# A change to a kernel

A Trainium2 kernel in raw Bass. Each change is traced through the code before it is run; then its result is given, and at the end why.

## The inputs

From the reference program:

~~~python
D_MODEL = 1024
BATCH = 1
SEQ = 512
DEPTH = 1
GDN_HEADS = 4
GDN_HEAD_DIM = 128
GDN_WIDTH = GDN_HEADS * GDN_HEAD_DIM
CONV_WIDTH = 4
GDN_CHUNK = 64
DSA_HEADS = 4
DSA_HEAD_DIM = 128
DSA_WIDTH = DSA_HEADS * DSA_HEAD_DIM
Q_RANK = 256
KV_RANK = 256
IDX_HEADS = 16
IDX_DIM = 64
IDX_TOPK_MAX = 256
Q_BLOCK = 128
REL_BUCKETS = 32
REL_MAX_DIST = 1024
PEER_HEADS = 8
PEER_KEYS = 128
PEER_EXPERTS = PEER_KEYS * PEER_KEYS
PEER_KEY_DIM = 256
PEER_TOPK = 16
PEER_BLOCK = 128
MIX_WIDTH = GDN_WIDTH + DSA_WIDTH
IN_SPLIT_SIZES = (GDN_WIDTH, GDN_WIDTH, GDN_WIDTH, GDN_WIDTH, GDN_HEADS, GDN_HEADS,
                  Q_RANK, KV_RANK, IDX_DIM, IDX_HEADS)
IN_WIDTH = sum(IN_SPLIT_SIZES)
EPS = 1e-6
F32 = jnp.float32
kernel_name = "hybrid_gdn_dsa_peer_block"
_drawn_inputs = setup_inputs
def setup_inputs(seed: int = 0) -> dict:
    key = jax.random.key(seed)
    ks = jax.random.split(key, 24)
    nrm = lambda k, shape, s: jax.random.normal(k, shape, F32) * s
    gain = lambda k, shape: 1.0 + 0.02 * jax.random.normal(k, shape, F32)
    dt = jnp.exp(jax.random.uniform(ks[4], (DEPTH, GDN_HEADS), F32, math.log(1e-3), math.log(1e-1)))
    return {
        "x": nrm(ks[0], (BATCH, SEQ, D_MODEL), 1.0),
        "ln1_g": gain(ks[1], (DEPTH, D_MODEL)),
        "w_in": nrm(ks[2], (DEPTH, D_MODEL, IN_WIDTH), D_MODEL ** -0.5),
        "conv_w": nrm(ks[3], (DEPTH, CONV_WIDTH, 3 * GDN_WIDTH), CONV_WIDTH ** -0.5),
        "a_log": jnp.log(jax.random.uniform(ks[5], (DEPTH, GDN_HEADS), F32, 1.0, 16.0)),
        "dt_bias": dt + jnp.log(-jnp.expm1(-dt)),
        "gdn_norm_g": gain(ks[6], (DEPTH, GDN_HEAD_DIM)),
        "q_norm_g": gain(ks[7], (DEPTH, Q_RANK)),
        "kv_norm_g": gain(ks[8], (DEPTH, KV_RANK)),
        "w_q_up": nrm(ks[9], (DEPTH, Q_RANK, DSA_WIDTH), Q_RANK ** -0.5),
        "w_qidx_up": nrm(ks[10], (DEPTH, Q_RANK, IDX_HEADS * IDX_DIM), Q_RANK ** -0.5),
        "w_kv_up": nrm(ks[11], (DEPTH, KV_RANK, 2 * DSA_WIDTH), KV_RANK ** -0.5),
        "idx_ln_g": gain(ks[12], (DEPTH, IDX_DIM)),
        "idx_ln_b": nrm(ks[13], (DEPTH, IDX_DIM), 0.02),
        "w_out": nrm(ks[14], (DEPTH, MIX_WIDTH, D_MODEL), MIX_WIDTH ** -0.5),
        "ln2_g": gain(ks[15], (DEPTH, D_MODEL)),
        "peer_w_query": nrm(ks[16], (DEPTH, D_MODEL, PEER_HEADS * PEER_KEY_DIM), D_MODEL ** -0.5),
        "peer_sub_keys_1": nrm(ks[17], (DEPTH, PEER_HEADS, PEER_KEYS, PEER_KEY_DIM // 2), (PEER_KEY_DIM // 2) ** -0.5),
        "peer_sub_keys_2": nrm(ks[18], (DEPTH, PEER_HEADS, PEER_KEYS, PEER_KEY_DIM // 2), (PEER_KEY_DIM // 2) ** -0.5),
        "peer_u": nrm(ks[19], (DEPTH, PEER_EXPERTS, D_MODEL), D_MODEL ** -0.5),
        "peer_v": nrm(ks[20], (DEPTH, PEER_EXPERTS, D_MODEL), PEER_HEADS ** -0.5),
        "rel_bias": nrm(ks[21], (REL_BUCKETS, DSA_HEADS), 0.5),
        "final_g": gain(ks[22], (D_MODEL,)),
    }
def setup_inputs(seed=0):
    import zlib
    import numpy as np
    out = dict(_drawn_inputs(seed))
    spreads = {}
    factors = {'gdn_norm_g': 21.178,
     'q_norm_g': 3.041,
     'kv_norm_g': 5.239,
     'idx_ln_g': 3.426,
     'idx_ln_b': 3.719,
     'final_g': 7.969,
     'ln2_g': 7.972}
    for name, (base, spread) in spreads.items():
        noise = np.random.default_rng([zlib.crc32(name.encode()), seed]).standard_normal(out[name].shape)
        drawn = base * np.exp(spread * noise) if base else spread * noise
        out[name] = __import__('jax').numpy.asarray(drawn.astype(out[name].dtype))
    for name, factor in factors.items():
        out[name] = (out[name] * factor).astype(out[name].dtype)
    return out
~~~

## The kernel

This version passes the check below. Parts that the changes do not touch are left out, as marked.

~~~python
from contextlib import ExitStack
import math
import numpy as np
import concourse.bass as bass
from concourse import mybir
F32 = mybir.dt.float32
F32R = mybir.dt.float32r
U32 = mybir.dt.uint32
BF16 = mybir.dt.bfloat16
F16 = mybir.dt.float16
GATE_SCALE = 2.0 ** 15
ACT = mybir.ActivationFunctionType
# ... lines 13 to 15 left out
T = 512
NB = T // P
D = 1024
DC = D // P
# ... lines 20 to 32 left out
PAD = CONV - 1
OWN = NB - 1
EARLY_DOTS = 104
DENSE = NB - 1
# ... lines 37 to 39 left out
NPROJ = 21
# ... lines 41 to 53 left out
def constants():
# ... lines 55 to 72 left out
    for level in range(LEVELS):
        w = 1 << level
        low = lambda r, c: (r // (2 * w) == c // (2 * w)) & (r // w % 2 == 1) & (c // w % 2 == 0)
        if level == 0:
            chunk[:, K_M0] = low(r, c)
        chunk[:, K_MT + level] = low(c, r)
# ... lines 79 to 94 left out
class Tables:
# ... lines 96 to 98 left out
        self.bank = [outer.enter_context(nc.psum_tensor(f"bank{i}", [P, T], F32)) for i in range(6)]
# ... lines 100 to 114 left out
    def per_block(self, k):
        return self.chunk(k).unsqueeze(1).to_broadcast([P, NB, CHUNK])
def blocks(ap):
    return ap.rearrange("p (b c) -> p b c", b=NB)
def in_stage(t, a, x, proj, conv, hi, lo, x_hi, x_lo, sq, spare, parts):
# ... lines 120 to 123 left out
    (gains_in, ones_in, rest_in, w_high, w_low, summed, stored, high, low, rough_high, rough_low, squared,
     paired, added, rooted, inverted, normed) = (t.sem("in_" + k) for k in (
         "gains_in", "ones_in", "rest_in", "w_high", "w_low", "summed", "stored", "high", "low", "rough_high",
# ... lines 127 to 132 left out
    slots = [proj[:, NPROJ - DC + c, PAD:PAD + T] for c in range(DC)]
# ... lines 134 to 138 left out
    bank = lambda i: t.bank[i % 4]
    with nc.Block() as block:
# ... lines 141 to 155 left out
        def _(act):
# ... lines 157 to 165 left out
            def highs(cs):
                for c in cs:
                    act.wait_ge(normed, c + 1)
                    f(hi[:, c, :], slots[c], ACT.Copy).then_inc(high, 1)
# ... lines 170 to 220 left out
        def _(dve):
# ... lines 222 to 228 left out
            def norms(cs):
                for c in cs:
                    stt(slots[c], x[:, c, :], weight(c), inv, ALU.mult, ALU.mult).then_inc(normed, 1)
# ... lines 232 to 278 left out
        def _(pool):
            for c in range(DC):
                pool.wait_ge(high, c + 1)
                nc.gpsimd.tensor_tensor(lo[:, c, :], slots[c], hi[:, c, :].bitcast(F32), ALU.subtract).then_inc(low, 1)
        @block.tensor
        def _(pe):
            mm = nc.tensor.matmul
            for i in range(NPROJ):
# ... lines 287 to 291 left out
                highs, lows, high_made, low_made = (x_hi, x_lo, rough_high, rough_low) if i < LEAD else (hi, lo, high, low)
# ... lines 293 to 321 left out
class Tail:
    OUT, LEAD, N = DC, 4, DC + 2 * PH
    def __init__(self, t, x, mix, hi, lo, x_hi, x_lo, qy, raw, whi, wlo, inv, w_out, w_query, u, u_hi, u_lo, ahead):
# ... lines 325 to 330 left out
        (self.w_high, self.w_low, self.w_low_first, self.summed, self.delta_high, self.delta_low, self.unit_low,
         self.out_stored, self.x_high, self.x_low, self.squared, self.acc, self.added, self.rooted, self.inverted,
         self.normed, self.high, self.low, self.q_stored) = (t.sem("tail_" + k) for k in (
             "w_high", "w_low", "w_low_first", "summed", "delta_high", "delta_low", "unit_low",
             "out_stored", "x_high", "x_low", "squared", "acc", "added", "rooted", "inverted",
             "normed", "high", "low", "q_stored"))
# ... lines 337 to 433 left out
    def gpsimd(self, pool):
# ... lines 435 to 443 left out
        for c in range(DC):
            pool.wait_ge(self.high, c + 1)
            tt(self.lo[:, c, :], self.y[:, c, :], self.hi[:, c, :].bitcast(F32), ALU.subtract).then_inc(self.low, 1)
    def products(self, pe, i, cs):
        mm, s, bank = self.t.nc.tensor.matmul, i % 2, self.bank(i)
        if cs[0] == 0:
            pe.wait_ge(self.w_low_first, i + 1)
        for c in cs:
# ... lines 452 to 454 left out
            elif i == 0 and c == H:
                pe.wait_ge(self.unit_low, NB * H)
# ... lines 457 to 461 left out
    def grouped(self, pe, i):
        mm, s, bank = self.t.nc.tensor.matmul, i % 2, self.bank(i)
        early = self.OUT <= i < self.OUT + self.LEAD
        high, low = (self.x_hi, self.x_lo) if early else (self.hi, self.lo)
# ... lines 466 to 480 left out
        for c in range(DC):
            if i == self.OUT:
                pe.wait_ge(self.x_low, c + 1)
            elif i == self.OUT + self.LEAD:
                pe.wait_ge(self.low, c + 1)
            last = mm(bank[:], self.whi[:, s, w[c]], low[:, c, :], start=False, stop=c == DC - 1)
# ... lines 487 to 496 left out
def mixer_stage(t, proj, conv, mix, hi, lo, qy, raw, front, tail, first_tiles, a_in):
# ... lines 498 to 521 left out
    units = [(b, h) for b in range(NB) for h in range(H)]
# ... lines 523 to 526 left out
    with ExitStack() as ctx:
# ... lines 528 to 530 left out
        ab = sb("ab", [P, NB, 8])
# ... lines 532 to 539 left out
        w_idx = sb("w_idx", [P, NB, IH])
# ... lines 541 to 543 left out
        HALF = NB * CHUNK
        half0, half1 = slice(0, HALF), slice(HALF, 2 * HALF)
        halves = (slice(0, CHUNK), slice(CHUNK, P))
        square = [slice(b * CHUNK, (b + 1) * CHUNK) for b in range(NB)]
# ... lines 548 to 583 left out
        def by_block(ap, width=P):
            return lambda h: ap.rearrange("p (b h) -> p b h", h=H)[:, :, h:h + 1].to_broadcast([P, NB, width])
        with nc.Block() as block:
# ... lines 587 to 611 left out
            def _(pool):
# ... lines 613 to 621 left out
                for b in range(1, NB):
# ... lines 623 to 628 left out
                def sum_bias(b):
                    S, o = (b + 1) * P, (NB - 1 - b) * P
# ... lines 631 to 653 left out
            def _(dve):
# ... lines 655 to 673 left out
                link(tt_(r3(xa), ab[:, :, 0:H], v[:, V_DTB:V_DTB + H].unsqueeze(1).to_broadcast([P, NB, H]), ALU.add))
# ... lines 675 to 691 left out
                tt_(r3(g_neg), r3(sp_), ea[:, 0:H].unsqueeze(1).to_broadcast([P, NB, H]), ALU.mult).then_inc(s["chain"], 1)
# ... lines 693 to 770 left out
                u4 = mt_u.rearrange("p h (b c) -> p h b c", b=NB)
# ... lines 772 to 787 left out
                def logits(u):
                    b, h = units[u]
                    S, o = (b + 1) * P, (NB - 1 - b) * P
# ... lines 791 to 969 left out
            def _(pe):
                mm, tr = nc.tensor.matmul, nc.tensor.transpose
                ident, ones = t.c(C_ID), t.c(C_ONES)
                for b in range(NB):
# ... lines 974 to 1001 left out
                def products(h):
# ... lines 1003 to 1005 left out
                    for src, bank in ((k, 1), (conv[:, 2 * H + h, :], 2)):
                        for b in range(NB):
# ... lines 1008 to 1011 left out
                    for b in range(NB):
# ... lines 1013 to 1076 left out
                for h in range(H):
# ... lines 1078 to 1086 left out
                    for b in range(NB):
# ... lines 1088 to 1127 left out
                for h in range(H):
# ... lines 1129 to 1135 left out
                    for b in range(NB):
# ... lines 1137 to 1140 left out
                    for b in range(NB):
# ... lines 1142 to 1227 left out
def value_layer(t, raw, v_d, gates_d, active_d, w_own, ahead, v_hi, v_lo, w, w_hi, w_lo, own, kept, x, last_d, out_d, small):
    nc = t.nc
    N = PK
    RING = 4
# ... lines 1232 to 1237 left out
    LATE = 4 * (SLOTS - EARLY_DOTS)
# ... lines 1239 to 1246 left out
    y = x[:].rearrange("p c t -> p (c t)").rearrange("p (b n) -> p b n", b=NB)
# ... lines 1248 to 1259 left out
    def sync(sp):
        def eight(i, z, head):
# ... lines 1262 to 1264 left out
            if not head:
                sp.dma_start(gate[z], gates_d[:, :, bass.ds(8 * u, 8), :]).then_inc(ld_g[z], 16)
            for k in range(4 if head else 0, 8):
# ... lines 1268 to 1289 left out
    def scalar(act):
        def eight(i, z, head):
            u = 2 * i + z
            for k in range(2 if head else 0, 8):
# ... lines 1294 to 1298 left out
        def gelus(u):
            if u == LATE // 8:
                act.wait_ge(dot, SLOTS)
                late = slice(EARLY_DOTS, SLOTS)
# ... lines 1303 to 1324 left out
    def gpsimd(pool):
        for k in range(RING, N):
            pool.wait_ge(added, k - RING + 1)
            ahead["gather"]([k])
            m = EARLY_DOTS + RING + (k - RING) // 4
# ... lines 1330 to 1333 left out
    def vector(dve, first_weights):
        def minus(out, a, high, done):
            nc.vector.tensor_tensor(out, a, high.bitcast(F32), ALU.subtract).then_inc(done, 1)
        def eight(i, z, head):
            u = 2 * i + z
            dve.wait_ge(ld_g[z], 16 * (i + 1))
            def own_rows(k):
                e, j, turn = 8 * u + k, k % 4, 2 * u + k // 4 + 1
                if k % 4 == 0 and not (isinstance(i, int) and 8 * u >= LATE):
                    r = 2 * z + k // 4
                    column = EARLY_DOTS + 2 * u + k // 4
                    dve.wait_ge(u_rows_in[r], 16 * (EARLY_DOTS // RING + i + 1))
# ... lines 1346 to 1349 left out
                if not (head and k == 0):
# ... lines 1351 to 1353 left out
            for k in range(8):
# ... lines 1355 to 1357 left out
                if not (head and k < 2):
# ... lines 1359 to 1365 left out
                if head and k == 1:
# ... lines 1367 to 1369 left out
                if not (head and k == 0):
                    own_rows(k)
        def weights(u):
            if u == LATE // 8 + 1:
                dve.wait_ge(late_gelu, 1)
                late = slice(EARLY_DOTS, SLOTS)
# ... lines 1376 to 1435 left out
def route_stage(t, x, qy, y, hi, lo, raw, front, back, u_hi, u_lo, u_d, gates_d, active_d, v_d, eidx, w_own, ahead, last_d, out_d):
    nc = t.nc
    N = PK
    BODY, BODIES = 16, (4, DENSE, 1)
    BRIDGE = 4
    START = (0, NB * BODY + BRIDGE, (NB + DENSE) * BODY + BRIDGE, NB * BODY)
    LAST = N - START[2]
    TOK = 8
    RING = 4
# ... lines 1445 to 1452 left out
    s = {n: t.sem("rt_" + n) for n in (
        "chain", "picked", "scores", "taken", "tops", "exps", "listed", "chosen", "turned", "slots_t", "slots",
        "iota", "hots", "hot", "placed", "moved", "gelu", "kept")}
    with ExitStack() as ctx:
# ... lines 1457 to 1491 left out
        def run(eng, step):
            for i in range(BODIES[0]):
                for j in range(BODY):
                    step(0, i, j, i == 0)
            for j in range(BRIDGE):
                step(3, 0, j, True)
            for j in range(BODY):
                step(1, 0, j, True)
            with eng.Fori(1, BODIES[1]) as i:
                for j in range(BODY):
# ... lines 1502 to 1504 left out
        def number(phase, i, j):
            return START[phase] + BODY * i + j
        def turn(phase, i, j):
            return START[phase] // 4 + BODY // 4 * i + j // 4
        def tokens(i):
            return slice(OWN * P, (OWN + 1) * P) if i == 0 else slice((i - 1) * P, i * P)
        def low_wait(eng, phase, i, j):
            if phase in (0, 3):
                eng.wait_ge(u_low, number(phase, i, j) + 1)
            else:
                eng.wait_ge(u_low_late, number(phase, i, j) + 1 - START[1])
        with nc.Block() as block:
            @block.sync
            def _(sp):
# ... lines 1519 to 1523 left out
                def four(i, late, base):
                    for par in range(4):
                        e = 4 * i + par
                        sp.wait_ge(u_low_late if late else u_low, e - 3 - base)
                        load(e, par)
                        store(e - 6, (par - 6) % 4)
                for e in range(4, 8):
                    sp.wait_ge(u_low, e - 3)
                    load(e, e % 4)
                    if e >= 6:
                        store(e - 6, e - 6)
                with sp.Fori(2, START[1] // 4 + 1) as i:
                    four(i, False, 0)
                with sp.Fori(START[1] // 4 + 1, N // 4) as i:
                    four(i, True, START[1])
                for par in range(2):
                    sp.wait_ge(sent[par], 16 * 2 * 2 * DENSE)
                sp.dma_start(ahead["gate"][0], gates_d[:, :, 0:8, :]).then_inc(ahead["g"][0], 16)
                for e in range(4):
                    sp.wait_ge(kept_a[e], 16)
                    sp.dma_start(ahead["act"][e], active_d[e]).then_inc(ahead["w"][e], 16)
                for e in range(4):
                    sp.wait_ge(u_low_late, N - START[1] - 3 + e)
                    sp.dma_start(raw[:, e, :], v_d[:, e, :]).then_inc(ahead["v"][e], 16)
                    store(N - 6 + e, (e - 6) % 4)
                for e in range(N - 2, N):
                    store(e, e % 4)
                then_sync(sp)
            @block.scalar
            def _(act):
                a = nc.scalar.activation
                def gelu(e, par, uses):
                    act.wait_ge(first, e + 1)
                    if uses is not None:
                        act.wait_ge(kept_a[par], 16 * uses)
                    a(act_s[:, par, :], t.bank[par % 2][:, 0:TD], ACT.Gelu).then_inc(active, 1)
                def send(i, j):
                    chunk, half = (j - 3) // 4, (j - 3) % 4
                    if half == 0:
                        act.wait_ge(s["moved"], 2 * (BODY * i + j + 1))
                    if half < 2:
                        rows = slice(half * PK // 2, (half + 1) * PK // 2)
                        act.dma_start(gates_d[:, bass.ds(4 * i + chunk, 1), rows, :],
                                      table[chunk % 2][:, rows, :]).then_inc(sent[chunk % 2], 16)
                def move(i, j, head):
                    at, chunk = BODY * i + j, j // 4
                    if j % 4 == 0 and not (head and chunk < 2):
                        act.wait_ge(sent[chunk % 2], 16 * 2 * (2 * i + chunk // 2))
                    for g in range(2):
                        act.wait_ge(s["placed"], 2 * at + g + 1)
                        col = j % 4 * TOK + 4 * g
                        a(table[chunk % 2][:, :, col:col + 4],
                          t.bank[2 + 2 * (j % 2) + g][:].rearrange("p (n e) -> p e n", n=4),
                          ACT.Copy, scale=1.0 / GATE_SCALE).then_inc(s["moved"], 1)
                def exponents(i):
                    act.wait_ge(s["tops"], i + 1)
                    a(soft[:], soft[:], ACT.Exp).then_inc(s["exps"], 1)
                def keep_slots(i, bank):
                    act.wait_ge(s["slots_t"], i)
                    cols = tokens(i)
                    for k in range(2):
                        a(slot[:, cols, k, :], bank[:, k * P:(k + 1) * P].unsqueeze(2).to_broadcast([P, P, 2]), ACT.Copy)
                    chosen = bank[:, 2 * P:3 * P]
                    a(piece[:, 0, cols, :], chosen.unsqueeze(2).to_broadcast([P, P, 2]), ACT.Copy, scale=GATE_SCALE)
                    a(gate[:, cols], chosen, ACT.Copy, scale=GATE_SCALE).then_inc(s["slots"], 1)
                def step(phase, i, j, head):
                    e = number(phase, i, j)
                    if phase == 0 and j == 0 and i:
                        act.wait_ge(s["scores"], PH * i)
                        a(qb, qy[:, :, tokens(i)], ACT.Copy).then_inc(s["picked"], 1)
                    fresh = head and phase == 0 and j < 2
                    if not fresh:
                        act.wait_ge(ld_u[j % 4], 16 * (turn(phase, i, j) + 1))
                        act.wait_ge(first, e - 1)
                        a(u_hi[:, j % 2, :], raw[:, j % 4, :], ACT.Copy).then_inc(u_high, 1)
                        old = not (head and phase == 0 and j < 6)
                        gelu(e - 2, (j - 2) % 4, turn(phase, i, j - 2) if old else None)
                    if phase == 0 and i and j == 1:
                        exponents(i - 1)
                    if phase == 0 and i >= 2 and j == 10:
                        keep_slots(i - 1, t.bank[3])
                    if phase == 1 and head and j == 1:
                        exponents(NB - 1)
                    if phase == 1 and head and j == 4:
                        keep_slots(NB - 1, t.bank[4])
                    if phase == 1:
                        if j >= 2:
                            move(i, j - 2, head)
                        elif not head:
                            move(i - 1, BODY + j - 2, False)
                        if j >= 2 and not (head and j < 5):
                            send(i, j - 2)
                        elif j < 2 and not head:
                            send(i - 1, BODY + j - 2)
                    if phase == 2:
                        if j < 2:
                            move(BODIES[1] - 1, BODY + j - 2, False)
                        if 1 <= j < 3:
                            send(BODIES[1] - 1, BODY + j - 2)
                run(act, step)
                act.wait_ge(ahead["v"][0], 16)
                act.wait_ge(first, N - 1)
                then_split(act, 0, 0, 0)
                gelu(N - 2, 2, N // 4 - 1)
                then_follow(act, 0, 0)
                act.wait_ge(ahead["v"][1], 16)
                act.wait_ge(first, N)
                then_split(act, 1, 1, 1)
                gelu(N - 1, 3, N // 4 - 1)
                act.wait_ge(s["placed"], 2 * BODY * BODIES[1])
                act.wait_ge(dot, EARLY_DOTS)
                a(ahead["h_tok"], h_tok[:], ACT.Copy).then_inc(s["kept"], 1)
                a(gelu_own[:, 0:EARLY_DOTS], dots[:, 0:EARLY_DOTS], ACT.Gelu).then_inc(s["gelu"], 1)
                then_follow(act, 1, 1)
                then_scalar(act)
            @block.gpsimd
            def _(pool):
                def low(e):
                    pool.wait_ge(u_high, e + 1)
                    nc.gpsimd.tensor_tensor(u_lo[:, e % 2, :], raw[:, e % 4, :], u_hi[:, e % 2, :].bitcast(F32),
                                            ALU.subtract).then_inc(u_low, 1)
                gather = ahead["gather_u"]
                for e in range(2, BODY + 1):
                    low(e)
# ... lines 1648 to 1657 stand in the diff
                then_gpsimd(pool)
            @block.vector
            def _(dve):
                d = nc.vector
                links = [0]
                def link(ins):
                    links[0] += 1
                    ins.then_inc(s["chain"], 1)
                    dve.wait_ge(s["chain"], links[0])
                def low(e, j):
                    dve.wait_ge(u_high, e + 1)
                    d.tensor_tensor(u_lo[:, j % 2, :], raw[:, j % 4, :], u_hi[:, j % 2, :].bitcast(F32),
                                    ALU.subtract).then_inc(u_low_late, 1)
                def take_dot(k, r, landed):
                    dve.wait_ge(rows_in[r], landed)
                    if not (isinstance(k, int) and k == 0):
                        dve.wait_ge(dot, k)
                    d.scalar_tensor_tensor(waste[:], ring[:, r, :], 1.0, h_tok[:], ALU.mult, ALU.mult,
                                           accum_out=dots[:, bass.ds(k, 1)]).then_inc(dot, 1)
                def early_dot(k):
                    take_dot(k, k % RING, 16 * (k // RING + 1))
                def best_keys(i):
                    for h in range(PH):
                        u = PH * i + h
                        dve.wait_ge(s["scores"], u + 1)
                        sc = [t.bank[2 + h % 4][:, side * PK:(side + 1) * PK] for side in range(2)]
                        d.max(val[:, 0, h, 0:8], sc[0])
                        link(d.max(val[:, 1, h, 0:8], sc[1]))
                        for side in range(2):
                            d.max_index(num[:, side, h, 0:8], val[:, side, h, 0:8], sc[side])
                            ins = d.match_replace(work[:, side, :], val[:, side, h, 0:8], sc[side], TAKEN)
                        ins.then_inc(s["taken"], 1)
                        dve.wait_ge(s["taken"], u + 1)
                        d.max(val[:, 0, h, 8:16], work[:, 0, :])
                        link(d.max(val[:, 1, h, 8:16], work[:, 1, :]))
                        for side in range(2):
                            ins = d.max_index(num[:, side, h, 8:16], val[:, side, h, 8:16], work[:, side, :])
                        link(ins)
                        if i:
                            early_dot(DOTS[0] * (i - 1) + h)
                            if h == 1:
                                finish(i - 1)
                def best_pairs(i):
                    for at, (a0, a1, wide) in zip(STARTS_OF, CAND_ROWS):
                        n = a1 - a0
                        last = d.tensor_tensor(
                            cand[:, :, at:at + n * wide].rearrange("p h (a b) -> p h a b", a=n),
                            val[:, 0, :, a0:a1].unsqueeze(3).to_broadcast([P, PH, n, wide]),
                            val[:, 1, :, 0:wide].unsqueeze(2).to_broadcast([P, PH, n, wide]), ALU.add)
                    link(last)
                    for h in range(PH):
                        link(d.max(top[:, h, 0:8], cand[:, h, :]))
                        d.max_index(pos[:, h, 0:8], top[:, h, 0:8], cand[:, h, :])
                        link(d.match_replace(cwork[:], top[:, h, 0:8], cand[:, h, :], TAKEN))
                        link(d.max(top[:, h, 8:16], cwork[:]))
                        link(d.max_index(pos[:, h, 8:16], top[:, h, 8:16], cwork[:]))
                        if i and h % 2:
                            early_dot(DOTS[0] * (i - 1) + PH + h // 2)
                    d.tensor_tensor(soft[:], top[:], top[:, :, 0:1].to_broadcast([P, PH, PTOP]),
                                    ALU.subtract).then_inc(s["tops"], 1)
                def halve(ap, width):
                    link(d.tensor_tensor(ap[..., 0:width], ap[..., 0:width], ap[..., width:2 * width], ALU.add))
                def list_experts(i):
                    flat = lambda ap: ap.rearrange("p (k two) -> p k two", two=2).unsqueeze(1).to_broadcast(
                        [P, SLOTS, PTOP // 2, 2])
                    pairs_of = lambda ap: ap.unsqueeze(2).to_broadcast([P, SLOTS, PTOP // 2, 2])
                    per_head = lambda ap: ap.unsqueeze(2).to_broadcast([P, PH, PTOP, PTOP])
                    by_head = lambda ap: ap.rearrange("p (h k) a -> p h k a", h=PH)
                    d.tensor_copy(pos_two[:], pos[:].rearrange("p h k -> p (h k)").unsqueeze(2).to_broadcast([P, SLOTS, 2]))
                    link(d.tensor_copy(num_f[:], num[:]))
                    one = num_f[:, 0].rearrange("p h (m e) -> p h m e", e=2)
                    d.tensor_copy(second[:], num_f[:, 1])
                    d.tensor_tensor(step1[:, :, 1, :], one[:, :, :, 1], one[:, :, :, 0], ALU.subtract)
                    d.tensor_tensor(step1[:, :, 0, 1:], one[:, :, 1:, 0], one[:, :, :-1, 1], ALU.subtract)
                    d.tensor_copy(step1[:, :, 0, 0:1], one[:, :, 0, 0:1])
                    link(d.tensor_tensor(mask.rearrange("p n (k two) -> p n k two", two=2), pairs_of(pos_two[:]),
                                         flat(rows[:, 0, :]), ALU.is_ge))
                    d.tensor_tensor(by_head(prod[:, 0]), by_head(mask),
                                    per_head(step1[:].rearrange("p h e m -> p h (e m)")), ALU.mult)
                    link(d.tensor_tensor(prod[:, 1].rearrange("p n (k two) -> p n k two", two=2),
                                         mask.rearrange("p n (k two) -> p n k two", two=2), flat(rows[:, 1, :]), ALU.mult))
                    own_dot = lambda q: early_dot(DOTS[0] * (i - 1) + PH + PH // 2 + q) if i else None
                    own_dot(0)
                    both = prod.rearrange("p s n a -> p (s n) a")
                    halve(both, 8)
                    halve(both, 4)
                    own_dot(1)
                    if i >= 2:
                        dve.wait_ge(s["slots_t"], i - 1)
                    link(d.tensor_reduce(out[:, 0:2, :].rearrange("p s n -> p (s n)"), both[..., 0:4], AX.X, ALU.add))
                    link(d.tensor_tensor(col_two[:], pos_two[:], out[:, 1, :].unsqueeze(2).to_broadcast([P, SLOTS, 2]),
                                         ALU.subtract))
                    link(d.tensor_tensor(mask.rearrange("p n (k two) -> p n k two", two=2), pairs_of(col_two[:]),
                                         flat(iota[:]), ALU.is_equal))
                    own_dot(2)
                    link(d.tensor_tensor(by_head(prod[:, 0]), by_head(mask), per_head(second[:]), ALU.mult))
                    halve(prod[:, 0], 8)
                    halve(prod[:, 0], 4)
                    link(d.tensor_reduce(out[:, 2, :], prod[:, 0, :, 0:4], AX.X, ALU.add))
                    own_dot(3)
                    if i == 0:
                        d.scalar_tensor_tensor(eidx[:], out[:, 0, :], float(PK), out[:, 2, :],
                                               ALU.mult, ALU.add).then_inc(s["listed"], 1)
                def finish(i):
                    dve.wait_ge(s["exps"], i + 1)
                    link(d.tensor_reduce(total[:], soft[:], AX.X, ALU.add))
                    link(d.reciprocal(total[:], total[:]))
                    gates_out = out[:, 3, :] if i else gate_own[:]
                    d.tensor_tensor(gates_out.rearrange("p (h k) -> p h k", h=PH), soft[:],
                                    total[:].unsqueeze(2).to_broadcast([P, PH, PTOP]), ALU.mult).then_inc(s["chosen"], 1)
                def split_gates(i):
                    dve.wait_ge(s["slots"], i)
                    cols = tokens(i)
                    link(d.tensor_tensor(rest[:], gate[:, cols], piece[:, 0, cols, 0], ALU.subtract))
                    link(d.tensor_copy(piece[:, 1, cols, :], rest[:].unsqueeze(2).to_broadcast([P, P, 2])))
                def hots(i, j, head):
                    at = BODY * i + j
                    if not (head and j < 2):
                        dve.wait_ge(s["placed"], 2 * (at - 1))
                    pairs_of = lambda ap, n: ap.unsqueeze(2).to_broadcast([P, n, P // 2, 2])
                    row = row_of[:].rearrange("p (k two) -> p k two", two=2).unsqueeze(1).to_broadcast(
                        [P, 2 * TOK, P // 2, 2])
                    d.tensor_tensor(hot[:, j % 2].rearrange("p n s (k two) -> p (n s) k two", two=2), row,
                                    pairs_of(slot[:, bass.ds(at * TOK, TOK)].rearrange("p n s two -> p (n s) two"),
                                             2 * TOK), ALU.is_equal).then_inc(s["hots"], 1)
                    dve.wait_ge(s["hots"], at + 1)
                    for k in range(2):
                        last = d.tensor_tensor(
                            gated[:, j % 2, k].rearrange("p n (k two) -> p n k two", two=2),
                            hot[:, j % 2, :, 1, :].rearrange("p n (k two) -> p n k two", two=2),
                            pairs_of(piece[:, k, bass.ds(at * TOK, TOK), :], TOK), ALU.mult)
                    last.then_inc(s["hot"], 1)
                d.tensor_copy(iota[:], t.c(C_IOTA)[:, 0:PTOP])
                d.tensor_copy(row_of[:], t.c(C_IOTA))
                link(d.tensor_copy(rows[:].rearrange("p a b -> p (a b)"), t.vec[:, V_ROWS:V_ROWS + 2 * PTOP]))
                for i in range(NB):
                    if i == 1:
                        dve.wait_ge(s["turned"], 1)
                    best_keys(i)
                    best_pairs(i)
                    if i >= 2:
                        split_gates(i - 1)
                    list_experts(i)
                def step(phase, i, j, head):
                    if phase == 0:
                        return
                    if phase == 1 and head and j == 2:
                        finish(NB - 1)
                    if phase == 1 and head and j == 6:
                        split_gates(NB - 1)
                    low(number(phase, i, j), j)
                    if phase == 1:
                        hots(i, j, head)
                    per, tiles = DOTS[phase], LAST if phase == 2 else BODY
                    for q in range(per * j // tiles, per * (j + 1) // tiles):
                        column = FIRST_DOT[phase] + per * i + q
                        landed = 16 * (FIRST_DOT[phase] // RING + per // RING * i + q // RING + 1)
                        take_dot(column, q % RING, landed)
                for j in range(BODY):
                    step(1, 0, j, True)
                with dve.Fori(1, BODIES[1]) as i:
                    for j in range(BODY):
                        step(1, i, j, False)
                for j in range(LAST):
                    if j == LAST - 2:
                        dve.wait_ge(s["placed"], 2 * BODY * BODIES[1])
                        then_clear(dve)
                    step(2, 0, j, True)
                def first_weights():
                    dve.wait_ge(s["kept"], 1)
                    dve.wait_ge(s["gelu"], 1)
                    link(d.tensor_tensor(w_own[:, 0:EARLY_DOTS], gelu_own[:, 0:EARLY_DOTS], gate_own[:, 0:EARLY_DOTS],
                                         ALU.mult))
                then_vector(dve, first_weights)
            @block.tensor
            def _(pe):
                mm = nc.tensor.matmul
                pe.wait_ge(keys_in, 16)
                def turn_slots(i, bank):
                    pe.wait_ge(s["chosen"], i + 1)
                    for k, row in enumerate((0, 2, 3)):
                        last = nc.tensor.transpose(bank[:, k * P:(k + 1) * P], out[:, row, :], t.c(C_ID))
                    last.then_inc(s["slots_t"], 1)
                def step(phase, i, j, head):
                    e = number(phase, i, j)
                    if phase == 0 and j < PH:
                        h = j
                        if j == 0 and i:
                            pe.wait_ge(s["picked"], i)
                        if not (head and h < 4):
                            pe.wait_ge(s["taken"], PH * i + h - 3)
                        if i == 3 and h == 1:
                            pe.wait_ge(s["slots"], 1)
                        for side in range(2):
                            k = 2 * h + side
                            last = mm(t.bank[2 + h % 4][:, side * PK:(side + 1) * PK],
                                      qb[:, k, :] if i else qy[:, k, tokens(0)],
                                      keys[:, k, :], start=True, stop=True)
                        last.then_inc(s["scores"], 1)
                    if phase == 0 and head and j == 2:
                        for c in range(DC):
                            last = nc.tensor.transpose(h_tok[:, c * P:(c + 1) * P],
                                                       y[:, c, OWN * P:(OWN + 1) * P], t.c(C_ID))
                        last.then_inc(s["turned"], 1)
                    pe.wait_ge(u_high, e + 1)
                    if not (head and phase == 0 and j < 2):
                        pe.wait_ge(active, e - 1)
# ... lines 1865 to 1870 stand in the diff
                    for c in range(DC):
                        last = mm(bank, u_lo[:, j % 2, chunk[c]], hi[:, c, 0:TD], start=False, stop=c == DC - 1)
                    last.then_inc(first, 1)
# ... lines 1874 to 1884 stand in the diff
                        pe.wait_ge(s["hot"], at + 1)
                        for g in range(2):
                            if not (head and j < 2):
                                pe.wait_ge(s["moved"], 2 * at + g - 3)
                            for n in range(4):
                                tok = 4 * g + n
                                for k in range(2):
                                    last = mm(t.bank[2 + 2 * (j % 2) + g][:, n * P:(n + 1) * P],
                                              hot[:, j % 2, tok, 0, :], gated[:, j % 2, k, tok, :],
                                              start=k == 0, stop=k == 1)
                            last.then_inc(s["placed"], 1)
                run(pe, step)
                def free(bank):
                    if bank is t.bank[2]:
                        pe.wait_ge(s["moved"], 2 * BODY * BODIES[1])
                    elif bank is t.bank[0]:
                        pe.wait_ge(active, N)
                    elif bank is t.pair:
                        pe.wait_ge(s["kept"], 1)
                then_tensor(pe, free)
def peer_buffers(t, sb, qy, y, u_rows, v_rows, eidx):
    RING = 4
    ring = qy[:, 0:2 * RING, :].rearrange("p (r c) t -> p r (c t)", r=RING)
    rows_in = [t.sem(f"va_rows_in{i}") for i in range(RING)]
    u_ring = y[:].rearrange("p (r c) t -> p r (c t)", r=RING)
    u_rows_in = [t.sem(f"rt_rows_in{i}") for i in range(RING)]
    dot = t.sem("rt_dot")
    def gather_u(k):
        if k >= RING:
            t.nc.gpsimd.wait_ge(dot, k - RING + 1)
        t.nc.gpsimd.indirect_dma_start(
            out=u_ring[:, k % RING, :], out_offset=None, in_=u_rows,
            in_offset=bass.IndirectOffsetOnAxis(ap=eidx[:, k:k + 1], axis=0)).then_inc(u_rows_in[k % RING], 16)
    def gather(ks):
        for k in ks:
            t.nc.gpsimd.indirect_dma_start(
                out=ring[:, k % RING, :], out_offset=None, in_=v_rows,
                in_offset=bass.IndirectOffsetOnAxis(ap=eidx[:, k:k + 1], axis=0)).then_inc(rows_in[k % RING], 16)
    return {"v": [t.sem(f"va_v_loaded{i}") for i in range(4)], "w": [t.sem(f"va_w_loaded{i}") for i in range(4)],
            "g": [t.sem(f"va_gates_loaded{i}") for i in range(2)], "rows": rows_in, "ring": ring, "gather": gather,
            "u_ring": u_ring, "u_rows": u_rows_in, "dot": dot, "gather_u": gather_u,
            "h_tok": qy[:, 12:14, :].rearrange("p c t -> p (c t)"), "waste": sb("own_waste", [P, D], BF16),
            "dots": sb("own_dots", [P, PH * PTOP], F32), "gelu_own": sb("own_gelu", [P, PH * PTOP], F32),
            "gate_own": sb("own_gates", [P, PH * PTOP], F32)}
def build(nc, a):
    with ExitStack() as outer:
        t = Tables(nc, outer)
        def aligned(ctx, name, unit):
            short = -nc.sbuf_base % unit
            if short:
                ctx.enter_context(nc.sbuf_tensor(name, [P, short // 4], F32))
        aligned(outer, "stream_place", LINE)
        x = outer.enter_context(nc.sbuf_tensor("x_stream", [P, DC, T], F32))
        def twins(ctx, name, rows):
            at = nc.sbuf_base
            whole = ctx.enter_context(nc.sbuf_tensor(name, [P, rows, T], F32))
            return whole, nc.alloc_sbuf_tensor_at(name + "_parts", [P, rows, T], F32R, offset=at)
        (hi_rows, hi), (lo_rows, lo), (raw_rows, rough_hi), (front_rows, rough_lo) = (
            twins(outer, k, DC) for k in ("hi", "lo", "raw", "front"))
        qy, in_parts = twins(outer, "qy", 2 * PH)
        y = outer.enter_context(nc.sbuf_tensor("h2", [P, DC, T], F32))
        raw = raw_rows[:].rearrange("p (e c) t -> p e (c t)", e=4)
        front = front_rows[:].rearrange("p c t -> p (c t)")
        ahead = {"u": [nc.alloc_semaphore(name=f"rt_u_loaded{i}") for i in range(4)],
                 "keys": nc.alloc_semaphore(name="rt_keys"),
                 "u_high": nc.alloc_semaphore(name="rt_u_high"), "u_low": nc.alloc_semaphore(name="rt_u_low")}
        def first_tiles(sp):
            sp.dma_start(front[:, 0:2 * PH * P], a["keys"].rearrange("p a b -> p (a b)")).then_inc(ahead["keys"], 16)
            for e in range(4):
                sp.dma_start(raw[:, e, :], a["u"][e]).then_inc(ahead["u"][e], 16)
        with ExitStack() as inner:
            place = nc.sbuf_base
            proj = inner.enter_context(nc.sbuf_tensor("proj", [P, NPROJ + 1, PAD + T + 1], F32))
            u_parts = nc.alloc_sbuf_tensor_at("rt_u_parts", [P, 4, D], F32R, offset=place)
            u_hi, u_lo = u_parts[:, 0:2, :], u_parts[:, 2:4, :]
            aligned(inner, "conv_place", LINE)
            conv, conv_parts = twins(inner, "conv", QKV_T)
            in_stage(t, a, x, proj, conv, hi, lo, rough_hi, rough_lo, y, qy, in_parts)
            weights = proj[:, CQ0:CQ0 + 4, :].rearrange("p r t -> p (r t)")[:, 0:2 * D].rearrange("p (s n) -> p s n", s=2)
            w_parts = [conv_parts[:, k * H:(k + 1) * H, :].rearrange("p (s c) t -> p s (c t)", s=2) for k in (1, 2)]
# ... lines 1965 to 2023 left out
def kernel(**inputs):
# ... lines 2025 to 2029 left out
    a["out"] = nc.dram_tensor("out_dram", (NB, P, D), F32, kind="ExternalOutput").ap()
# ... lines 2031 to 2037 left out
~~~

## The check

Each version is built for the chip and then run in the instruction-level simulator with its race detector on. The run must end, and the outputs must be finite and agree with the reference within bounds. A version can fail by a data race, a semaphore race, a deadlock, NaN or inf, wrong values, a read of memory that it has not written, or a refusal by the build. The simulator fills memory that was never written with NaN and refuses most reads of bytes that still belong to an earlier tile.

## Change 1, to the kernel above

~~~diff
--- before.py
+++ after.py
@@ -1648,10 +1648,12 @@
                 pool.wait_ge(s["listed"], 1)
                 pool.wait_ge(s["turned"], 1)
                 gather(0)
-                for e in range(BODY + 1, START[1]):
+                for e in range(BODY + 1, START[1] - BRIDGE):
                     low(e)
                     gather(e - BODY)
-                for k in range(START[1] - BODY, EARLY_DOTS + RING):
+                for e in range(START[1] - BRIDGE, START[1]):
+                    low(e)
+                for k in range(START[1] - BRIDGE - BODY, EARLY_DOTS + RING):
                     gather(k)
                 pool.wait_ge(s["placed"], 2 * BODY * BODIES[1])
                 ahead["gather"](range(RING))
@@ -1865,6 +1867,9 @@
                     bank = t.bank[j % 2][:, 0:TD]
                     chunk = [slice(c * P, (c + 1) * P) for c in range(DC)]
                     for c in range(DC):
+                        if phase == 1 and head and j == 3 and c == 2:
+                            pe.wait_ge(s["moved"], 3)
+                            turn_slots(NB - 1, t.bank[4])
                         mm(bank, u_hi[:, j % 2, chunk[c]], hi[:, c, 0:TD], start=c == 0, stop=False)
                         mm(bank, u_hi[:, j % 2, chunk[c]], lo[:, c, 0:TD], start=False, stop=False)
                     low_wait(pe, phase, i, j)
@@ -1874,11 +1879,9 @@
                     if phase == 0 and i >= 2 and j == 9:
                         pe.wait_ge(s["taken"], PH * i + 6)
                         turn_slots(i - 1, t.bank[3])
-                    if phase == 1 and head and j == 3:
-                        pe.wait_ge(s["moved"], 3)
-                        turn_slots(NB - 1, t.bank[4])
-                        pe.wait_ge(s["slots"], NB - 1)
                     if phase == 1:
+                        if head and j == 3:
+                            pe.wait_ge(s["slots"], NB - 1)
                         at = BODY * i + j
                         if head and j == 0:
                             pe.wait_ge(s["slots"], NB - 2)
~~~

### Trace

1. The diff, hunk by hunk.
 - Hunk 1 (Pool queue): the loop pairing `low(e)` with `gather(e - BODY)` now stops at `START[1] - BRIDGE`. The last `BRIDGE` lows run without gathers, and the trailing gather loop starts `BRIDGE` earlier. Touched: `u_lo`, `u_low`, `u_ring` (memory of `y`), `u_rows_in`, waits on `u_high` and `dot`.
 - Hunk 2 (tensor queue): `wait moved 3` and `turn_slots(NB - 1, t.bank[4])` now sit inside the first c loop of head step j = 3, before c = 2. Touched: banks 1 and 4, `moved`, `chosen`, `slots_t`, `out`.
 - Hunk 3 (tensor queue): the old place loses those lines. `pe.wait_ge(s["slots"], NB - 1)` stays, under `if phase == 1`.

2. Numbers. T = 512 and P = 128, so NB = 4 and DENSE = 3. With BODY = 16, `START = (0, 68, 116, 64)`. N = PK = 128, so LAST = 12. RING = 4, EARLY_DOTS = 104.

3. Are all lows and gathers still issued once? Old: lows 17..67 with gathers 1..51, then gathers 52..107. New: lows 17..63 with gathers 1..47, lows 64..67, gathers 48..107. Adding `gather(0)`, the set is 0..107 in ascending order both ways. `u_low` receives the same increments in the same order.

4. Does `u_lo` lose an ordering now that lows 64..67 skip the `dot` waits? `low(e)` writes slot e % 2 after `pool.wait_ge(u_high, e + 1)`. ACT makes that increment after `act.wait_ge(first, e - 1)`, when tile e - 2, the previous reader of the slot, is finished. For e = 64: `u_high` 65, `first` 63, tile 62 complete. For e = 67: `first` 66, tile 65 complete. DVE's `low(68)` needs `u_high` 69 and so `first` 67, meaning tile 66 is done with slot 0. The dot waits carried none of this.

5. Could gathers 48..51 overwrite a ring slot still being read? `gather_u(k)` waits `dot >= k - RING + 1`: gather 48 waits 45, so dot 44, the reader of slot 0, is done. The last, gather 107, waits 104. That wait moves with the call. Reusing `u_rows_in[k % 4]` is ordered too: dot k - 4 first waited for the full earlier landing. The skill's DMA page asks for one semaphore per in-flight slot, and that holds.

6. Can delaying gathers 48..51 make a cycle? In `list_experts(3)` the last `own_dot(3)` is `DOTS[0]*2 + 15`. DOTS is left out, but each block makes 8 + 4 + 4 = 16 early dots, so contiguous numbering gives index 47. Dots 45..47 need gathers 45..47, issued at e = 61..63, unchanged. Index 48 belongs to DVE phase 1, j = 0 at the earliest, after `low(68)`. That low needs `u_high` 69, hence tile 66 and `u_low` 67. Pool supplies it after gather 47 (`dot >= 44`, reached by the end of `best_pairs(3)`) with no dot above that. Gather 48 follows low 67 and needs `dot` 45, which DVE gives in `list_experts(3)`. No edge points back.

7. Does anything run too early because tiles 64..67 may overtake DVE's `list_experts(3)`? ACT phase 3 makes only `u_hi` and `gelu`. `exponents(3)` waits `tops >= 4`. PE phase 1 waits `u_low_late`, which DVE raises after list_experts, and `hot` before any write to banks 2..5. Sync's load of e = 71 waits `u_low >= 68`, and raw's slot is then free. Each has its own wait.

8. Hunk 2: how often does the new block run? The guard `phase == 1 and head and j == 3 and c == 2` holds only in the unrolled `step(1, 0, 3, True)`, with Python integers. The Fori body's step call is left out; other printed calls of these helpers in the loop use head False, and the old block used the same guard. `slots_t` gets 1 at i = 2, 2 at i = 3, then 3 here, as `keep_slots(3)` expects.

9. Can PE, stopped inside tile 71, receive `moved` 3? ACT at j = 2 runs `move(0, 0)`, moved 1 and 2. At j = 3 it waits `first >= 70` (tile 69), converts tile 71, runs `gelu(69)` (active 70), then `move(0, 1)`: g = 0 needs `placed` 3 and gives `moved` 3. `placed` 3 comes from PE's step j = 1, already issued, once `hot` 2 comes. Moves at chunk 0 in the head skip the `sent` wait. `gelu(69)` needs `kept_a[1]` for 17 stores, tiles 1..65; store 65 is issued by sync at e = 71 behind `u_low` 68. None needs tile 71.

10. Can it receive `chosen` 4? DVE runs `finish(3)` at head j = 2, before `low(70)`. It waits `exps >= 4`, made by ACT at j = 1 under `tops` 4. Tile 70's own `low_wait` already needed `low(70)`, issued after finish on the same queue, so `chosen` does not depend on tile 71.

11. After the transposes: PE finishes tile 71 behind `u_low_late >= 4`, from DVE `low(71)` at j = 3. DVE's j = 2 work before it is `hots(0, 2)`, waiting `placed >= 2`, plus dots whose gathers follow low 67. Then PE waits `slots >= 3`. ACT at j = 4 waits `first >= 71`, that is tile 70, runs `gelu(70)`, then `keep_slots(3)` on `slots_t >= 3`. All is available, and the wait still precedes the write at j = 3.

12. Is bank 4 free at the new point? At at = 1 the placements use banks 4 and 5, at = 2 uses 2 and 3. `moved` 3 is exactly ACT's completed read of bank 4. ACT's next reads are bank 5 and banks 2 and 3, so no shared bank. PE next writes bank 4 at at = 3, after `slots >= 3`, when ACT has finished reading the transposes. The skill's PSUM page makes same-bank access by two engines a collision; here semaphores separate them.

13. Do the transposes damage the open group of tile 71? It lives in bank 1 (j % 2 = 1), opened with `start=c == 0`; two c values have accumulated. The transposes write bank 4, columns 0..383. By the skill's PSUM page, bits are cleared only in the written 2 KiB bank, so bank 1 keeps its bits and c = 2 accumulates. ACT is kept off bank 1: `gelu(69)` finished through `active >= 70`, and `gelu(71)` waits `first` 72, raised at the group's end.

14. Operands: the calls are identical to before: `out` rows 0, 2, 3, identity, bank 4. Rows 0 and 2 are written with `link` in `list_experts(3)` before row 3's `chosen` increment, and no later block rewrites `out`. fp32 matmuls carry their own stationary operand, so the neighbours c = 1 and c = 2 inherit none.

15. Weighing: both moves keep counts, order per queue and each buffer's wait. The riskiest new access is the transpose into bank 4 in the middle of tile 71's group; `pe.wait_ge(s["moved"], 3)` closes the bank side, and the separate bank closes the accumulation side. The remaining doubt lies in left-out lines, such as DOTS. The forecast is a pass.

Verdict before the run: it passes the check (chance of passing: 93 in 100).

### Result

The version passed the check. It also gave the right result on a Trainium2 chip.

## Why change 1 passed

A near version deadlocked:

~~~text
DeadlockException: Deadlock detected!
simulate(): machine quiescent with 15 timeline(s) still parked — deadlock:
  Core 0: PE waits for ACT, ACT waits for PE.
  The program has branches, so an instruction said to be still to come may never run.
  Core 0: PE is stuck at I-13341 (EventSemaphore, just before kernel.py:1841): rt_moved (Sem150) is 6 and must be >= 7. 
~~~

From that version to this one:

~~~diff
--- before.py
+++ after.py
@@ -1605,5 +1605,5 @@
                     if phase == 1 and head and j == 1:
                         exponents(NB - 1)
-                    if phase == 1 and head and j == 5:
+                    if phase == 1 and head and j == 4:
                         keep_slots(NB - 1, t.bank[4])
                     if phase == 1:
@@ -1806,5 +1806,5 @@
                     if phase == 1 and head and j == 2:
                         finish(NB - 1)
-                    if phase == 1 and head and j == 8:
+                    if phase == 1 and head and j == 6:
                         split_gates(NB - 1)
                     low(number(phase, i, j), j)
@@ -1868,4 +1868,7 @@
                     chunk = [slice(c * P, (c + 1) * P) for c in range(DC)]
                     for c in range(DC):
+                        if phase == 1 and head and j == 3 and c == 2:
+                            pe.wait_ge(s["moved"], 3)
+                            turn_slots(NB - 1, t.bank[4])
                         mm(bank, u_hi[:, j % 2, chunk[c]], hi[:, c, 0:TD], start=c == 0, stop=False)
                         mm(bank, u_hi[:, j % 2, chunk[c]], lo[:, c, 0:TD], start=False, stop=False)
@@ -1877,10 +1880,7 @@
                         pe.wait_ge(s["taken"], PH * i + 6)
                         turn_slots(i - 1, t.bank[3])
-                    if phase == 1 and head and j == 4:
-                        pe.wait_ge(s["moved"], 7)
-                        turn_slots(NB - 1, t.bank[4])
-                    if phase == 1 and head and j == 5:
-                        pe.wait_ge(s["slots"], NB - 1)
                     if phase == 1:
+                        if head and j == 3:
+                            pe.wait_ge(s["slots"], NB - 1)
                         at = BODY * i + j
                         if head and j == 0:
~~~

The easiest place to break is the round trip between PE and ACT over bank 4 in head phase 1. PE may transpose into bank 4 only once ACT has copied the placements out, yet ACT's in-order queue holds `keep_slots(NB - 1, t.bank[4])` before the `move` of the same step, and `keep_slots` waits on the `slots_t` that the transposes raise.

Here PE waits `pe.wait_ge(s["moved"], 3)`. `moved` 3 comes from `move(0, 1)`, which ACT runs at j = 3, one step before `keep_slots` at j = 4. The move needs `first` 70 and `placed` 3, neither from tile 71, so stopping inside tile 71's c loop closes no cycle. `slots` `NB - 1` is then waited before PE places into bank 4 again.

The near version turned at j = 4, after the j = 3 placements had refilled bank 4, so it had to wait `pe.wait_ge(s["moved"], 7)`. `moved` 7 is `move(0, 3)`, in ACT's j = 5 step, behind `keep_slots` at j = 5, which waits for those very transposes. The message shows it: `rt_moved` "is 6 and must be >= 7", PE waits for ACT, ACT for PE. The rule comes from the code, with the skill's FIFO ScalarE queue: a wait must be met by work queued ahead of the consumer that depends on it.

The trace in hindsight. Step 9 decided it, with step 11: `moved` 3 is reachable while PE stands inside tile 71, and `keep_slots` follows it. Two statements are inexact without changing the verdict. Step 12 lists ACT's next reads as bank 5 and banks 2 and 3, but at j = 4 `gelu(70)` reads bank 0 and `keep_slots` reads bank 4 before `move(0, 2)` reads banks 2 and 3; the read of bank 4 is safe because it waits for `slots_t` 3. Step 15 says that the order per queue is kept, but lows 65..67 now precede gathers 48..51 on Pool, and the transposes now stand inside tile 71's group on PE; only the order among the lows and among the gathers is kept. Recounted: START gives 68, 116 and 64; gathers 0..107 and lows 2..67 are each issued once; `gelu(69)` needs 17 stores; `u_low_late` 4 is `low(71)`. Step 6 rested on the left-out `DOTS`, step 8 on the left-out step call in the loop. The pass settles that neither made a deadlock in the runs made; the chip's right result supports the bank 4 and bank 1 reasoning of steps 12 and 13.

To carry over. When a PSUM hand-over between two in-order queues is moved by a step, check that the count the producer waits for is raised by work that stands in the consumer's queue before the instruction that waits for that producer.
